# A change to a kernel

A Trainium2 kernel in raw Bass. Each change is traced through the code before it is run; then its result is given, and at the end why.

## The inputs

From the reference program:

~~~python
D_MODEL = 1024
BATCH = 1
SEQ = 1024
DEPTH = 1
GRID_W = 64
EPS = 1e-6
SSD_HEADS = 16
SSD_HEADDIM = 64
D_SSD = SSD_HEADS * SSD_HEADDIM
SSD_GROUPS = 4
SSD_HPG = SSD_HEADS // SSD_GROUPS
SSD_STATE = 128
SSD_CHUNK = 128
CONV_W = 5
D_XBC = D_SSD + 2 * SSD_GROUPS * SSD_STATE
NA_HEADS = 16
NA_HEADDIM = 64
D_NA = NA_HEADS * NA_HEADDIM
NA_KH = 8
NA_KW = 16
NA_QB = 16
NA_KB = NA_QB + NA_KW
PEER_HEADS = 8
PEER_NKEYS = 128
PEER_EXPERTS = PEER_NKEYS * PEER_NKEYS
PEER_TOPK = 16
PEER_DKEY = 256
PEER_DHALF = PEER_DKEY // 2
PEER_CHUNK = 128
IN_SIZES = (D_SSD, D_XBC, SSD_HEADS, SSD_HEADS, 3 * D_NA, D_MODEL, D_MODEL)
D_IN = sum(IN_SIZES)
IN_OFFSETS = [int(o) for o in np.cumsum(IN_SIZES)[:-1]]
kernel_name = "hybrid_ssd_natten_peer_block"
_drawn_inputs = setup_inputs
def setup_inputs(seed: int = 0) -> dict:
    key = jax.random.key(seed)
    ks = jax.random.split(key, 32)
    f32 = jnp.float32
    nrm = lambda k, shape, s: jax.random.normal(k, shape, f32) * s
    dt0 = jnp.exp(jax.random.uniform(ks[8], (DEPTH, 2, SSD_HEADS), f32) * (np.log(0.1) - np.log(0.001)) + np.log(0.001))
    dt_bias = dt0 + jnp.log(-jnp.expm1(-dt0))
    a_log = jnp.log(jax.random.uniform(ks[9], (DEPTH, 2, SSD_HEADS), f32, 1.0, 16.0))
    return {
        "x": nrm(ks[0], (BATCH, SEQ, D_MODEL), 1.0),
        "c": nrm(ks[1], (BATCH, D_MODEL), 1.0),
        "w_ada": nrm(ks[2], (DEPTH, D_MODEL, 6 * D_MODEL), D_MODEL ** -0.5),
        "b_ada": nrm(ks[3], (DEPTH, 6 * D_MODEL), 0.01),
        "norm1_g": 1.0 + nrm(ks[4], (DEPTH, D_MODEL), 0.05),
        "w_in": nrm(ks[5], (DEPTH, D_MODEL, D_IN), D_MODEL ** -0.5),
        "conv_w": nrm(ks[6], (DEPTH, CONV_W, D_XBC), CONV_W ** -0.5),
        "conv_b": nrm(ks[7], (DEPTH, D_XBC), 0.01),
        "dt_bias_f": dt_bias[:, 0],
        "dt_bias_b": dt_bias[:, 1],
        "a_log_f": a_log[:, 0],
        "a_log_b": a_log[:, 1],
        "d_skip": 1.0 + nrm(ks[10], (DEPTH, SSD_HEADS), 0.1),
        "ssd_norm_g": 1.0 + nrm(ks[11], (DEPTH, D_SSD), 0.05),
        "w_ssd_br": nrm(ks[12], (DEPTH, D_SSD, D_MODEL), D_SSD ** -0.5),
        "na_rpb": nrm(ks[13], (DEPTH, NA_HEADS, 2 * NA_KH - 1, 2 * NA_KW - 1), 0.1),
        "w_na_br": nrm(ks[14], (DEPTH, D_NA, D_MODEL), D_NA ** -0.5),
        "w_out": nrm(ks[15], (DEPTH, D_MODEL, D_MODEL), D_MODEL ** -0.5),
        "norm2_g": 1.0 + nrm(ks[16], (DEPTH, D_MODEL), 0.05),
        "peer_wq": nrm(ks[17], (DEPTH, D_MODEL, PEER_HEADS * PEER_DKEY), D_MODEL ** -0.5),
        "peer_keys": nrm(ks[18], (DEPTH, 2, PEER_NKEYS, PEER_DHALF), PEER_DHALF ** -0.5),
        "peer_u": nrm(ks[19], (DEPTH, PEER_EXPERTS, D_MODEL), D_MODEL ** -0.5),
        "peer_v": nrm(ks[20], (DEPTH, PEER_EXPERTS, D_MODEL), PEER_HEADS ** -0.5),
        "final_g": 1.0 + nrm(ks[21], (D_MODEL,), 0.05),
    }
def setup_inputs(seed=0):
    import zlib
    import numpy as np
    out = dict(_drawn_inputs(seed))
    spreads = {}
    factors = {'b_ada': 3.12, 'conv_b': 6.682, 'd_skip': 4.704, 'ssd_norm_g': 2.842, 'na_rpb': 4.343}
    for name, (base, spread) in spreads.items():
        noise = np.random.default_rng([zlib.crc32(name.encode()), seed]).standard_normal(out[name].shape)
        drawn = base * np.exp(spread * noise) if base else spread * noise
        out[name] = __import__('jax').numpy.asarray(drawn.astype(out[name].dtype))
    for name, factor in factors.items():
        out[name] = (out[name] * factor).astype(out[name].dtype)
    return out
~~~

## The kernel

This version passes the check below. Parts that the changes do not touch are left out, as marked.

~~~python
import numpy as np
import concourse.bass as bass
from concourse import mybir
from contextlib import ExitStack
P = 128
SEQ, DM = 1024, 1024
TT = SEQ // P
KD = DM // P
HALF = 512
GRID_W, GRID_H = 64, SEQ // 64
EPS = 1e-6
SSD_HEADS, HEADDIM, GROUPS, HPG, STATE = 16, 64, 4, 4, 128
# ... lines 13 to 15 left out
NA_HEADS, NA_KH, NA_KW = 16, 8, 16
PAIRS = NA_HEADS // 2
# ... lines 18 to 21 left out
MODS = 6 * DM
BIAS_ROWS, BIAS_COLS = 17, 128
BIAS_PAD = 48
PAD_ROWS = (BIAS_ROWS + 1) // 2
SLOTS = 16
MASKED = -1.0e30
PEER_HEADS, NKEYS, TOPK, DHALF = 8, 128, 16, 128
QW = PEER_HEADS * 2 * DHALF
PICKS = PEER_HEADS * TOPK
LOWEST = -3.0e38
EARLY = 2
SOON = 2
LATE_BLOCKS = 6 + 2 + 2 + QW // HALF
def build_program(nc, a, out):
    f32, f32r = mybir.dt.float32, mybir.dt.float32r
    def scratch(name, shape):
        return nc.dram_tensor(name, shape, f32).ap()
    mod_scr = scratch("mod_scr", [MODS])
    rpb_scr = scratch("rpb_scr", [NA_HEADS, BIAS_ROWS, GRID_W, GRID_W])
    rpm_scr = scratch("rpm_scr", [PAIRS, P, SLOTS * GRID_W])
    n1_scr = scratch("n1_scr", [TT - EARLY, P, DM])
    qk_scr = scratch("qk_scr", [2 * DM, SEQ])
    zg_scr = scratch("zg_scr", [3, SEQ, DM])
    v_scr = scratch("v_scr", [PAIRS, P, TT, P])
    y_scr = scratch("y_scr", [SEQ, DM])
    h_scr = scratch("h_scr", [SEQ, DM])
    w_scr = scratch("w_scr", [2, P, KD, HALF])
    kept_scr = scratch("kept_scr", [LATE_BLOCKS, P, KD, HALF])
# ... lines 50 to 54 left out
    late_ssd = (x_scr, state_scr, bc_scr, tab_scr, mask_scr)
    w_in = a["w_in"][0].rearrange("(k p) n -> p k n", p=P)
    top = ExitStack()
    with top:
        def opener(ctx):
            def sb(name, shape, dt=f32):
                return ctx.enter_context(nc.sbuf_tensor(name, shape, dt))
            return sb
# ... lines 63 to 68 stand in the diff
            return held[-1]
        def retire_semaphores():
# ... lines 71 to 73 left out
        sb = opener(top)
        ident = sb("ident", [P, P])
        y_rstd = sb("y_rstd", [P, TT])
        mid = ExitStack()
        with mid:
# ... lines 79 to 83 left out
            ones = sbm("ones", [P, P])
            X = sbm("X", [P, TT, DM])
            BT = sbm("BT", [P, GROUPS, SEQ])
            CT = sbm("CT", [P, GROUPS, SEQ])
            dt = sbm("dt", [P, TT, 2 * SSD_HEADS])
            dA = sbm("dA", [P, TT, 2 * SSD_HEADS])
            front = ExitStack()
            with front:
                n1 = [opener(front)(f"n1_{part}", [P, KD, SEQ], f32r) for part in ("hi", "lo")]
                cT = opener(front)("cT", [P, KD])
                consts = (ident, upto, since, after, before, ones)
                ahead = [sem("b_wx0"), sem("b_wx1")], sem("b_small"), sem("b_hi"), sem("b_lo"), sem("b_xmm")
                ps_x0 = banks(front, "ps_x0", 2)
                split_room = ExitStack()
# ... lines 98 to 109 stand in the diff
    gates = [w_in[:, :, COL_GATES + c * HALF:COL_GATES + (c + 1) * HALF] for c in range(4)]
    gates += [w_in[:, :, COL_Z + c * HALF:COL_Z + (c + 1) * HALF] for c in range(2)]
    return (gates + [columns("w_ssd_br", c) for c in range(2)] + [columns("w_na_br", c) for c in range(2)]
            + [columns("peer_wq", c) for c in range(QW // HALF)])
def ahead_buffers(CT):
    small = CT[:, 2, :]
    w_first = [CT[:, b, :].rearrange("p (k n) -> p k n", k=KD) for b in range(2)]
    w_dt = small[:, P:P + 2 * SSD_HEADS * KD].rearrange("p (k n) -> p k n", k=KD)
    at = P + 2 * SSD_HEADS * KD
    return w_first, small[0:(CONV_W + 1) * XBC_BLOCKS, 0:P], w_dt, small[:, at:at + 2 * SSD_HEADS], small[:, at + 2 * SSD_HEADS:at + 4 * SSD_HEADS]
def stage_condition(nc, a, opener, banks, sem, consts, xs, whole, CT, w_in, n1, cT, n1_scr, ahead, ps_x0, x_order):
    ALU, ACT = mybir.AluOpType, mybir.ActivationFunctionType
    ident, upto, since, after, before, ones = consts
    ROWS = 3 * KD
# ... lines 124 to 126 left out
    with ctx:
        sb = opener(ctx)
# ... lines 129 to 131 left out
        cols = sb("colsA", [P, ROWS])
# ... lines 133 to 135 left out
        sumsq = sb("sumsqA", [P, TT])
# ... lines 137 to 141 left out
        s_ada = [sem(f"a_ada{k}") for k in range(KD)]
# ... lines 143 to 145 left out
        sq_done, mean_done, sqrt_done, rstd_done, scaled, mods_done, gain_done, tr_done, ev_act, ev_dve = (
            sem("a_sq"), sem("a_mean"), sem("a_sqrt"), sem("a_rstd"), sem("a_scaled"), sem("a_mods"), sem("a_gain"),
            sem("a_tr"), sem("a_evact"), sem("a_evdve"))
# ... lines 149 to 156 left out
        with nc.Block() as block:
# ... lines 158 to 265 left out
            def _(pe):
# ... lines 267 to 269 left out
                nc.tensor.transpose(ps_c[:, KD:KD + ROWS], rows[:, :], ident[0:ROWS, 0:ROWS]).then_inc(cps_done, 1)
                pe.wait_ge(const_zero, 6)
                pe.wait_ge(scaled, TT)
                for k in range(KD + 3):
# ... lines 274 to 285 left out
                    if q >= 0:
# ... lines 287 to 290 left out
                        for h in range(2):
# ... lines 292 to 298 stand in the diff
    RW, RS = 2, 2
# ... lines 300 to 308 left out
    PLACES, STAGED = KD + KH, 4
# ... lines 310 to 312 left out
    RA = 3
    EARLY_SPLITS = 6
    ctx = ExitStack()
    with ctx:
# ... lines 317 to 337 left out
        with ExitStack() as room:
# ... lines 339 to 342 left out
            bias = sb("bias", [P, 2, SLOTS, GRID_W])
# ... lines 344 to 353 left out
        ps_z0 = banks(ctx, "ps_z0", 1)
# ... lines 355 to 360 left out
        dt_mm, dtT_done, dt_act = sem("b_dtmm"), sem("b_dtT"), sem("b_dtact")
# ... lines 362 to 370 stand in the diff
        mask_zero, mask_done, bias_done = sem("q_mz"), sem("q_md"), sem("q_bd")
# ... lines 372 to 390 left out
        with nc.Block() as block:
            @block.sync
            def _(sp):
# ... lines 394 to 417 left out
                for m, (n, t) in enumerate(items):
# ... lines 419 to 429 left out
                    dst, src = zg_scr[what % 3, t * P:(t + 1) * P, half * HALF:(half + 1) * HALF], staged[:, m % STAGED, :]
                    if what == 3:
                        dst = v_scr[half * PAIRS // 2:(half + 1) * PAIRS // 2, :, t, :].rearrange("r q n -> q r n")
                        src = src.rearrange("q (r n) -> q r n", n=P)
                    sp.dma_start(dst, src).then_inc(s_st[m % STAGED], 16)
# ... lines 435 to 437 left out
                for b in range(QK_BLOCKS):
# ... lines 439 to 442 left out
                    sp.dma_start(qk_scr[b * P:(b + 1) * P, :], row[:, b % 2, :]).then_inc(s_row[b % 2], 16)
                    if b >= 1 and b - 1 + RA < QK_BLOCKS:
                        sp.wait_ge(ada_mm, b)
                        load_ada(b - 1 + RA)
                sp.wait_ge(rows_done, 1)
# ... lines 448 to 456 stand in the diff
                nc.gpsimd.memset(padded[:, :, 0:2], 0.0).then_inc(edge_done, 1)
                nc.gpsimd.memset(padded[:, :, SEQ + 2:SEQ + 4], 0.0).then_inc(edge_done, 1)
                for half, r0 in enumerate((0, PAD_ROWS)):
# ... lines 460 to 466 left out
                    for r in range(rows):
                        line = bias_pad[:, r, :]
                        skewed = bass.AP(line.tensor, line.offset + BIAS_PAD + NA_KW - 1, [list(line.ap[0]), [-1, GRID_W], [1, GRID_W]])
                        pool.dma_start(rpb_scr[:, r0 + r, :, :], skewed).then_inc(s_padw, 16)
# ... lines 471 to 679 left out
            def _(pe):
# ... lines 681 to 733 left out
                for b in range(QK_BLOCKS):
                    pe.wait_ge(q_lo, b + 1)
                    pe.wait_ge(q_row, b - 1) if b >= 2 else pe.wait_ge(x_ev, LAST + b)
                    for half in range(2):
                        cols = slice(half * HALF, (half + 1) * HALF)
# ... lines 739 to 747 left out
                nc.tensor.transpose(ps_rows[0:MB, 0:P], mod_cols[:, :], ident[:, :]).then_inc(rows_ps, 1)
def exact_products(nc, bank, stationary, moving, ks):
    for k in ks:
# ... lines 751 to 757 stand in the diff
    UNITS = SOON * GROUPS
    x_scr, state_scr, bc_scr, tab_scr, mask_scr = late_ssd
    TAB = TT * H
    AHEAD = 5
    ctx = ExitStack()
    with ctx:
        sb = opener(ctx)
        tabs = sb("tabs", [P, 6, TT, H])
        w_state = sb("w_state", [P, 2, TT, H])
        Bt = sb("Bt", [P, TT, GROUPS * STATE])
        back = sb("back", [P, SOON + 2, DM])
        fwd = sb("fwd", [P, SOON + 2, DM])
        d_skip = sb("d_skip", [P, H])
        xb_state = sb("xb_state", [P, 2, DM])
        tmp = sb("tmpD", [P, DM])
        x_dt = sb("x_dt", [P, SOON, 2, DM])
        xf_state = sb("xf_state", [P, 2, DM])
        rhs = sb("rhsD", [P, 2, 2, HPG, P])
        E = sb("E", [P, AHEAD, HPG, P])
        cb = sb("cb", [P, 2, 2, P])
        M = sb("M", [P, 2, 2, HPG, P])
# ... lines 779 to 785 stand in the diff
        ps_off = banks(ctx, "ps_off", 1)
        ps_st = banks(ctx, "ps_st", 2)
# ... lines 788 to 790 left out
        s_z = [sem("d_z0"), sem("d_z1")]
        bt_mm, bt_ev = sem("d_btmm"), sem("d_btev")
        xb_done, bst_mm, bst_done, zero_done = sem("d_xb"), sem("d_bstmm"), sem("d_bst"), sem("d_zero")
        rhs_done, a_mm, e_done, cb_mm, cb_done, m_done, y_mm, y_done = (
            sem("d_rhs"), sem("d_amm"), sem("d_e"), sem("d_cbmm"), sem("d_cb"), sem("d_m"), sem("d_ymm"), sem("d_y"))
# ... lines 796 to 804 stand in the diff
            return t.unsqueeze(2).broadcast_to([P, n, w])
        def heads(t):
            return t.rearrange("p (h e) -> p h e", e=HEADDIM)
        with nc.Block() as block:
            @block.sync
            def _(sp):
# ... lines 811 to 822 stand in the diff
                        sp.wait_ge(bst_done, TT - 1 - c)
                    keep_state(c, 1, back, s_back)
                    sp.dma_start(x_scr[c * P:(c + 1) * P, :], X[:, c, :]).then_inc(s_late, 16)
                for c in range(SOON, TT):
                    for i, src in enumerate((BT, CT)):
                        sp.dma_start(bc_scr[c, i, :, :].rearrange("p (g n) -> p g n", n=P), src[:, :, c * P:(c + 1) * P]).then_inc(s_late, 16)
                sp.wait_ge(tab_exp, 1)
                for d in range(2):
                    sp.dma_start(tab_scr[:, :, d * H:(d + 1) * H].rearrange("c p n -> p c n"), tabs[:, d, :, :]).then_inc(s_late, 16)
                for c in range(SOON, TT):
                    sp.wait_ge(fwd_done, c)
# ... lines 834 to 843 stand in the diff
                    sp.wait_ge(s_fwd[i], 16 * (TT - SOON) // 2)
            @block.gpsimd
            def _(pool):
                nc.gpsimd.memset(back[:, place(TT - 1), :], 0.0).then_inc(zero_done, 1)
                nc.gpsimd.memset(fwd[:, 0, :], 0.0).then_inc(zero_done, 1)
                def scale_x(c):
                    for d in range(2):
                        nc.gpsimd.tensor_tensor(heads(x_dt[:, c, d, :]), heads(X[:, c, :]), by_head(dt[:, c, d * H:(d + 1) * H]),
                                                ALU.mult).then_inc(xdt_done, 1)
                    nc.gpsimd.tensor_tensor(heads(Y[:, c, :]), heads(X[:, c, :]), by_head(d_skip[:, :]), ALU.mult).then_inc(skip_done, 1)
                def scale_back(n):
                    c = TT - 1 - n
                    if n >= 2:
                        pool.wait_ge(bst_mm, n - 1)
                    nc.gpsimd.tensor_tensor(heads(xb_state[:, n % 2, :]), heads(X[:, c, :]), by_head(w_state[:, 1, c, :]), ALU.mult).then_inc(xb_done, 1)
# ... lines 859 to 874 left out
            def _(act):
                def build_rhs(u):
                    c, g = divmod(u, GROUPS)
                    if u >= 2:
                        act.wait_ge(a_mm, u - 1)
                    for d, mask in ((0, upto), (1, since)):
                        for h in range(HPG):
# ... lines 882 to 896 stand in the diff
                    act.wait_ge(a_mm, u + 1)
                    if u >= AHEAD:
                        act.wait_ge(m_done, u - AHEAD + 1)
# ... lines 900 to 910 stand in the diff
                for d in range(2):
                    nc.vector.tensor_tensor(w_state[:, d, :, :], tabs[:, 2 + d, :, :], dt[:, :, d * H:(d + 1) * H], ALU.mult).then_inc(w_done, 1)
                v.wait_ge(zero_done, 2)
                for n in range(TT - 1):
# ... lines 915 to 919 left out
                    v.wait_ge(bst_mm, n + 1)
                    if SOON <= c - 1 < TT - 2:
                        v.wait_ge(s_back[(c - 1) % 2], 16 * ((TT - c) // 2))
                    nc.vector.tensor_tensor(back[:, place(c - 1), :], tmp[:, :], scan_banks[n % 2][:, :], ALU.add).then_inc(bst_done, 1)
# ... lines 924 to 946 left out
                for u in range(UNITS):
# ... lines 948 to 956 left out
                    nc.vector.tensor_tensor(off[:, u % 2, :, :].rearrange("p d (h e) -> p d h e", e=HEADDIM),
                                            ps_off[:, :].rearrange("p (d h e) -> p d h e", d=2, e=HEADDIM),
                                            tabs[:, 0:2, c, g * HPG:(g + 1) * HPG].unsqueeze(3).broadcast_to([P, 2, HPG, HEADDIM]),
# ... lines 960 to 965 left out
                        forward(u)
# ... lines 967 to 976 stand in the diff
                    nc.tensor.matmul(ps_a[0][:, i * TAB:(i + 1) * TAB], mat[:, :], dA[:, :, d * H:(d + 1) * H], start=True, stop=True)
                for d in range(2):
                    last = nc.tensor.matmul(ps_a[1][:, d * TAB:(d + 1) * TAB], ones[:, :], dA[:, :, d * H:(d + 1) * H], start=True, stop=True)
# ... lines 980 to 987 left out
                def states(c, x_src, dst, done):
# ... lines 989 to 991 left out
                    last.then_inc(done, 1)
# ... lines 993 to 1027 left out
                for u in range(UNITS):
# ... lines 1029 to 1050 left out
                    for d in range(2):
                        nc.tensor.matmul(y, ident[:, :], off[:, u % 2, d, :], start=(d == 0), stop=False)
                    pe.wait_ge(m_done, u + 1)
                    pe.wait_ge(xdt_done, 2 * (c + 1))
                    for h in range(HPG):
                        hc = slice(g * GP + h * HEADDIM, g * GP + (h + 1) * HEADDIM)
                        for d in range(2):
# ... lines 1058 to 1064 stand in the diff
    GRAIN_HEADS = 2
    GRAIN = GRAIN_HEADS * TOPK
# ... lines 1067 to 1069 left out
    QUADS = 4
    QUAD = P // QUADS
    BATCHES = GRAIN // QUADS
    RT, RW, RG, RS, RQ, SETS, MIX, RP = 2, 2, 2, 3, 2, 3, 2, 3
    LANE_BANKS = 3
    ctx = ExitStack()
    with ctx:
        sb = opener(ctx)
        keysT = sb("keysT", [P, 2, P])
        g_cols = sb("g_cols", [P, KD])
# ... lines 1080 to 1087 left out
        ring = sb("ring", [P, (RU + RV) * DM])
# ... lines 1089 to 1094 left out
        iota_i = sb("iota_i", [P, TOPK], u32)
        iota16 = sb("iota16", [P, TOPK])
# ... lines 1097 to 1120 left out
        tok = sb("tok", [P, RT, DM])
        gin = sb("gin", [P, RG, HALF])
        st_room = sb("st", [P, (RS + RQ) * HALF])
        st = st_room[:, 0:RS * HALF].rearrange("p (r n) -> p r n", r=RS)
# ... lines 1125 to 1132 left out
        ystat = sb("ystat", [P, 2])
# ... lines 1134 to 1141 left out
        s_tok = [sem(f"p_tok{r}") for r in range(RT)]
        s_gin = [sem(f"p_gin{r}") for r in range(RG)]
        s_gst = [sem(f"p_gst{r}") for r in range(RS)]
        s_in = [sem(f"p_in{r}") for r in range(SETS)]
        s_xin = [sem(f"p_x{r}") for r in range(MIX)]
# ... lines 1147 to 1152 stand in the diff
        half_done = sem("c_half")
        s_lead, s_core = [sem("e_lead0"), sem("e_lead1")], [sem("e_core0"), sem("e_core1")]
        d_scaled, d_cb = sem("e_scaled"), sem("e_cb")
        d_rhs, d_dec, d_e, d_m, d_off, d_offr, d_y, d_yr, d_gated, d_sq, d_mean, d_root, d_rstd = (
# ... lines 1157 to 1162 left out
        iota_done, zero_done, n2_held, n2_moved, topk_done = sem("f_iota"), sem("f_zero"), sem("f_n2held"), sem("f_n2moved"), sem("f_topk")
# ... lines 1164 to 1170 left out
        PASSES = tuple((t, t + 1) for t in range(0, TT, 2))
        ROWS = [tuple(range(2 * p[0], 2 * p[-1] + 2)) for p in PASSES]
        KEY0 = [first_row[rows[0]] // 2 * 2 for rows in ROWS]
        KEYS = [-(-(first_row[rows[-1]] + NA_KH - k0) // 2) for rows, k0 in zip(ROWS, KEY0)]
        BIAS0 = [min(slot0[r] for r in rows) for rows in ROWS]
        BIASES = [max(slot0[r] for r in rows) + NA_KH - b0 for rows, b0 in zip(ROWS, BIAS0)]
        def buffers(a_pass):
            base = ring if a_pass == 0 else lane
            at, views = 0, []
            nr, nk = len(ROWS[a_pass]), KEYS[a_pass]
            for shape in ((RP, nk * P), (RP, nr, P), (RP, nk, P), (RP, BIASES[a_pass], GRID_W), (2, 4, P), (2, HEADDIM)):
                n = 1
                for d in shape:
                    n *= d
                v = base[:, at:at + n]
                views.append(v.rearrange("p (a b) -> p a b", a=shape[0]) if len(shape) == 2 else
                             v.rearrange("p (a b c) -> p a b c", a=shape[0], b=shape[1]))
                at += n
            return views
        ATT = [buffers(p) for p in range(len(PASSES))]
        SH, GP = SSD_HEADS, HPG * HEADDIM
        GATED = {1: (2, 3, 4), 2: (5, 6, 7), 3: ()}
        def late_buffers():
            at, views = 0, []
            for n in (DM, 2 * DM, 2 * GROUPS * STATE, 4 * DM, MIX * DM, 4 * P, 2 * P, 2 * HPG * P, 2 * HPG * P, 2 * P):
                views.append(lane[:, at:at + n])
                at += n
# ... lines 1198 to 1384 left out
        def load_tok(sp, g):
# ... lines 1386 to 1388 left out
            sp.dma_start(tok[:, g % RT, :], y_scr[t * P:(t + 1) * P, :]).then_inc(s_tok[g % RT], 16)
        def load_gin(sp, g):
# ... lines 1391 to 1393 left out
            sp.dma_start(gin[:, g % RG, :], zg_scr[1 if what == "ssd" else 2, t * P:(t + 1) * P, c * HALF:(c + 1) * HALF]).then_inc(s_gin[g % RG], 16)
        def load_n1(sp, n):
# ... lines 1396 to 1398 left out
                sp.wait_ge(p_mm, number[set_last[f - SETS]] + 1)
# ... lines 1400 to 1425 stand in the diff
            if i == 0:
                sp.wait_ge(p_mm, last_before[t // 2] + 1)
                sp.dma_start(masks, mask_scr).then_inc(lead, 16)
            else:
                sp.wait_ge(d_scaled, 3 * (t - SOON))
# ... lines 1431 to 1669 left out
        def dve_recur(v, kind, t, g):
# ... lines 1671 to 1699 left out
            elif kind == "send":
                v.wait_ge(d_yr, (k + 1) * GROUPS)
                v.wait_ge(p_act, evac_at[JOBS.index(("mul", "gate", 5, t))][1])
                nc.vector.tensor_tensor(y, y, z_late[:, i, :], ALU.mult).then_inc(d_gated, 1)
            elif kind == "smean":
                v.wait_ge(d_sq, k + 1)
                s = ystat[:, k % 2:k % 2 + 1]
                nc.vector.tensor_scalar(s, s, 1.0 / DM, EPS, ALU.mult, ALU.add).then_inc(d_mean, 1)
            elif kind == "srstd":
                v.wait_ge(d_root, k + 1)
                nc.vector.reciprocal(y_rstd[:, t:t + 1], ystat[:, k % 2:k % 2 + 1]).then_inc(d_rstd, 1)
        RECUR = ("sload", "srhs", "sx", "sdec", "soff", "sy", "send", "smean", "sroot", "srstd")
        def pe_scores(pe, a_pass, u):
            kT, qd = ATT[a_pass][0:2]
            rows, g0 = ROWS[a_pass], UNITS_BEFORE[a_pass]
# ... lines 1715 to 1717 left out
            if u == 0:
                pe.wait_ge(zeroed, a_pass + 1)
                if a_pass:
# ... lines 1721 to 1727 stand in the diff
            nc.tensor.matmul(scores_bank(a_pass, u), qd[:, p % RP, i, :], kT[:, p % RP, k0:k0 + HALF], start=True, stop=True).then_inc(qk_done, 1)
        def pe_attend(pe, n, part):
            a_pass, it = JOBS[n][1:]
            kT, qd, V, bias, PT, raw = ATT[a_pass]
            rows, g0, units = ROWS[a_pass], UNITS_BEFORE[a_pass], ALL_UNITS[a_pass]
            nr, nk = len(rows), KEYS[a_pass]
            held = 2 if a_pass == 0 else 1
            if part == 0 and it < units and (a_pass == 0 or it == 0):
                pe_scores(pe, a_pass, it)
# ... lines 1737 to 1742 stand in the diff
                b0, odd = divmod(first_row[rows[i]] - KEY0[a_pass], 2)
                terms = [(slice(0, P), b, b0 + b) for b in range(odd, 4)]
                if odd:
                    terms = [(slice(GRID_W, P), 0, b0)] + terms + [(slice(0, GRID_W), 0, b0 + 4)]
# ... lines 1747 to 1820 left out
        def act_job(act, n):
# ... lines 1822 to 1859 left out
            else:
# ... lines 1861 to 1876 left out
                nc.scalar.activation(st[:, k % RS, :], bank, ACT.Sigmoid).then_inc(p_act, 1)
        dve_links = [0]
        def dve_attend(v, n):
            a_pass, it = JOBS[n][1:]
            kT, qd, V, bias, PT, raw = ATT[a_pass]
# ... lines 1882 to 1884 left out
            if a_pass == 0 and 0 <= u < units:
# ... lines 1886 to 1888 left out
                nc.vector.tensor_copy(PT[:, u % 2, :, :], turned_bank(a_pass, u).rearrange("p (b n) -> p b n", b=4)).then_inc(pt_ev, 1)
            u = it
# ... lines 1891 to 1896 stand in the diff
                nc.vector.tensor_tensor_reduce(out=probs[:, u % RS, GRID_W:], in0=scores_bank(a_pass, u),
                                               in1=bias[:, p % RP, s0:s0 + NA_KH, :].rearrange("p s c -> p (s c)"), scale=1.0, scalar=-LOWEST,
                                               op0=ALU.add, op1=ALU.min, accum_out=nmax[:, u % 2:u % 2 + 1]).then_inc(s_read, 1)
            u = it - 1
            if 0 <= u < units:
# ... lines 1902 to 1904 left out
                nc.vector.reciprocal(rinv[:, u % 4:u % 4 + 1], rsum[:, u % 4:u % 4 + 1]).then_inc(rinv_done, 1)
# ... lines 1906 to 1909 left out
        def dve_job(v, n):
            kind = JOBS[n][0]
            if kind == "open":
                a_pass = JOBS[n][1]
                qd = ATT[a_pass][1]
# ... lines 1915 to 1946 left out
            if n in number and evac_at[n][0]:
# ... lines 1948 to 1956 left out
                elif what == "out":
                    dve_link(v, nc.vector.tensor_tensor(prod[:, :], bank, gate1[:, c * HALF:(c + 1) * HALF], ALU.mult))
                    v.wait_ge(s_xin[t % MIX], 16 * (t // MIX + 1))
                    nc.vector.tensor_tensor(part, part, prod[:, :], ALU.add).then_inc(p_dve, 1)
                else:
# ... lines 1962 to 1967 left out
                    else:
                        if t >= SOON:
                            v.wait_ge(d_rstd, t - SOON + 1)
                        dve_link(v, nc.vector.scalar_tensor_tensor(out=prod[:, :], in0=bank, scalar=y_rstd[:, t:t + 1], in1=gin[:, g % RG, :],
                                                                   op0=ALU.mult, op1=ALU.mult))
                        nc.vector.tensor_tensor(part, part, prod[:, :], ALU.add).then_inc(p_dve, 1)
        with nc.Block() as block:
            @block.sync
            def _(sp):
                sp_job(sp, 0)
                for n in range(1, FIRST2):
                    sp_job(sp, n)
# ... lines 1980 to 1985 stand in the diff
                        load_block(sp, 0)
# ... lines 1987 to 1990 left out
                    if n == pair_ahead(7):
                        sp.dma_start(gate1[:, :], mod_scr[2 * DM:3 * DM].partition_broadcast(P)).then_inc(s_rows, 16)
                        sp.dma_start(shift2[:, :], mod_scr[3 * DM:4 * DM].partition_broadcast(P)).then_inc(s_rows, 16)
                        sp.dma_start(gain2[:, :], mod_scr[4 * DM:5 * DM].partition_broadcast(P)).then_inc(s_rows, 16)
                        sp.dma_start(small[:, 0:DM], a["norm2_g"][0].partition_broadcast(P)).then_inc(s_rows, 16)
                        sp.dma_start(gate2[:, :], mod_scr[5 * DM:6 * DM].partition_broadcast(P)).then_inc(s_end_rows, 16)
                        sp.dma_start(final_g[:, :], a["final_g"].partition_broadcast(P)).then_inc(s_end_rows, 16)
            @block.gpsimd
            def _(pool):
                nc.gpsimd.iota(iota_i[:, :], pattern=[[1, TOPK]], base=0, channel_multiplier=0).then_inc(iota_done, 1)
                nc.gpsimd.memset(spread[:, :, :], 0.0).then_inc(zero_done, 1)
                pool.wait_ge(s_rows, 64)
                for c in range(2):
                    blk = blocks.index(("out", c))
                    pool.wait_ge(s_w[blk % RW], 16 * (blk // RW + 1))
                    nc.gpsimd.tensor_tensor(scaled_out[:, c, :, :], w[:, blk % RW, :, :], gate1[:, c * HALF:(c + 1) * HALF].unsqueeze(1).broadcast_to([P, KD, HALF]),
# ... lines 2007 to 2026 stand in the diff
            def _(pe):
                for n in range(FIRST2):
                    for part in range(pe_parts(n)):
                        pe_job(pe, n, part)
                    if n == CLOSE_AT[0]:
# ... lines 2032 to 2034 left out
                        nc.tensor.transpose(ps_turn[:, 2 * P:2 * P + KD], small[0:KD, DM:DM + P], ident[0:KD, 0:KD]).then_inc(small_mm, 1)
# ... lines 2036 to 2392 left out
~~~

## The check

Each version is built for the chip and then run in the instruction-level simulator with its race detector on. The run must end, and the outputs must be finite and agree with the reference within bounds. A version can fail by a data race, a semaphore race, a deadlock, NaN or inf, wrong values, a read of memory that it has not written, or a refusal by the build. The simulator fills memory that was never written with NaN and refuses most reads of bytes that still belong to an earlier tile.

## Change 1, to the kernel above

~~~diff
--- before.py
+++ after.py
@@ -63,6 +63,8 @@
         def banks(ctx, name, n):
             return ctx.enter_context(nc.psum_tensor(name, [P, n * HALF], f32))
         stored = nc.alloc_semaphore(name="out_stored")
+        y_kept = nc.alloc_semaphore(name="y_kept")
+        rows_kept = [nc.alloc_semaphore(name=f"qk_rows_kept{i}") for i in range(2)], nc.alloc_semaphore(name="mod_rows_kept")
         held = []
         def sem(name):
             held.append(nc.alloc_semaphore(name=name))
@@ -98,12 +100,12 @@
                 x_order = [[opener(split_room)(f"w_x_{part}{i}", [P, KD, P], f32r) for part in ("hi", "lo")] for i in range(2)]
                 stage_condition(nc, a, opener, banks, sem, consts, X, BT, CT, w_in, n1, cT, n1_scr, ahead, ps_x0, x_order)
                 stage_front(nc, a, opener, banks, sem, w_in, ident, ones, n1, cT, X, BT, CT, dt, dA, rpb_scr, zg_scr, v_scr, qk_scr, mod_scr, rpm_scr, kept_scr,
-                            ahead, ps_x0, x_order, split_room)
+                            ahead, ps_x0, x_order, split_room, rows_kept)
             retire_semaphores()
-            stage_ssd(nc, a, opener, banks, sem, consts, X, BT, CT, dt, dA, zg_scr, y_rstd, y_scr, late_ssd)
+            stage_ssd(nc, a, opener, banks, sem, consts, X, BT, CT, dt, dA, zg_scr, y_scr, late_ssd, y_kept, rows_kept)
         retire_semaphores()
         stage_tail(nc, a, opener, banks, sem, ident, mod_scr, rpm_scr, n1_scr, qk_scr, zg_scr, v_scr, y_scr, h_scr, w_scr, kept_scr, w_in,
-                   y_rstd, late_ssd, out, stored)
+                   y_rstd, late_ssd, y_kept, out, stored)
 def late_weights(a, w_in):
     def columns(name, c):
         return a[name][0].rearrange("(k p) n -> p k n", p=P)[:, :, c * HALF:(c + 1) * HALF]
@@ -292,7 +294,7 @@
                             last = exact_products(nc, ps_x0[:, h * HALF:(h + 1) * HALF], lambda part, i: x_order[0][part][:, i, :],
                                                   lambda part, i: n1[part][:, i, h * HALF:(h + 1) * HALF], [q])
                 last.then_inc(x_mm, 1)
-def stage_front(nc, a, opener, banks, sem, w_in, ident, ones, n1, cT, X, BT, CT, dt, dA, rpb_scr, zg_scr, v_scr, qk_scr, mod_scr, rpm_scr, kept_scr, ahead, ps_x0, x_order, split_room):
+def stage_front(nc, a, opener, banks, sem, w_in, ident, ones, n1, cT, X, BT, CT, dt, dA, rpb_scr, zg_scr, v_scr, qk_scr, mod_scr, rpm_scr, kept_scr, ahead, ps_x0, x_order, split_room, rows_kept):
     f32r = mybir.dt.float32r
     ALU, ACT = mybir.AluOpType, mybir.ActivationFunctionType
     NH2 = 2 * SSD_HEADS
@@ -362,9 +364,10 @@
         s_wz = [sem("z_w0"), sem("z_w1")]
         s_st = [sem(f"z_st{i}") for i in range(STAGED)]
         z_hi, z_lo, z_used, z_mm, z_act = sem("z_hi"), sem("z_lo"), sem("z_used"), sem("z_mm"), sem("z_act")
-        s_ada, s_modw = [sem(f"q_ada{i}") for i in range(RA)], sem("q_modw")
+        s_ada = [sem(f"q_ada{i}") for i in range(RA)]
+        s_row, s_modw = rows_kept
         ada_sum, ada_mm, cols_done, rows_ps, rows_done = sem("q_adasum"), sem("q_adamm"), sem("q_cols"), sem("q_rowsps"), sem("q_rows")
-        s_wqk, s_row = [sem("q_w0"), sem("q_w1")], [sem("q_row0"), sem("q_row1")]
+        s_wqk = [sem("q_w0"), sem("q_w1")]
         q_hi, q_lo, q_mm, q_row = sem("q_hi"), sem("q_lo"), sem("q_mm"), sem("q_row")
         s_kept_w = sem("b_keptw")
         s_bias, s_kept = [sem("q_bias0"), sem("q_bias1")], [sem("q_kept0"), sem("q_kept1")]
@@ -448,9 +451,6 @@
                 sp.dma_start(mod_scr[2 * DM:].rearrange("(r p) -> r p", p=P), mod_rows[:, :]).then_inc(s_modw, 16)
                 for r in range(STAGED):
                     sp.wait_ge(s_st[r], 16 * len(range(r, len(items), STAGED)))
-                sp.wait_ge(s_modw, 32)
-                for i in range(2):
-                    sp.wait_ge(s_row[i], 16 * KD)
                 sp.wait_ge(s_kept_w, 16 * LATE_BLOCKS)
             @block.gpsimd
             def _(pool):
@@ -751,7 +751,7 @@
         for n, (left, right) in enumerate(((0, 0), (0, 1), (1, 0))):
             last = nc.tensor.matmul(bank, stationary(left, k), moving(right, k), start=(k == 0 and n == 0), stop=(k == KD - 1 and n == 2))
     return last
-def stage_ssd(nc, a, opener, banks, sem, consts, X, BT, CT, dt, dA, zg_scr, y_rstd, y_scr, late_ssd):
+def stage_ssd(nc, a, opener, banks, sem, consts, X, BT, CT, dt, dA, zg_scr, y_scr, late_ssd, y_kept, rows_kept):
     ALU, ACT = mybir.AluOpType, mybir.ActivationFunctionType
     ident, upto, since, after, before, ones = consts
     H, GP = SSD_HEADS, HPG * HEADDIM
@@ -779,7 +779,6 @@
         off = sb("off", [P, 2, 2, GP])
         Y = sb("Y", [P, SOON, DM])
         z = sb("z", [P, 2, DM])
-        sumsq = sb("sumsqD", [P, SOON])
         ps_a = [banks(ctx, f"ps_a{i}", 1) for i in range(2)]
         ps_cb = banks(ctx, "ps_cb", 1)
         ps_y = banks(ctx, "ps_y", 2)
@@ -796,9 +795,9 @@
         off_mm, off_read, skip_done, xdt_done, xf_done, fst_mm, fwd_done, faded, bfaded, gated = (
             sem("d_offmm"), sem("d_offread"), sem("d_skipped"), sem("d_xdt"), sem("d_xf"), sem("d_fstmm"),
             sem("d_fwd"), sem("d_faded"), sem("d_bfaded"), sem("d_gated"))
-        s_y, s_late = sem("d_ykept"), sem("d_late")
+        s_late = sem("d_late")
+        s_row, s_modw = rows_kept
         s_back, s_fwd = [sem("d_back0"), sem("d_back1")], [sem("d_fwd0"), sem("d_fwd1")]
-        summed, sq_done, rs_done = sem("d_summed"), sem("d_sq"), sem("d_rs")
         def place(c):
             return c if c < SOON else SOON + c % 2
         def by_head(t, n=H, w=HEADDIM):
@@ -811,12 +810,13 @@
                 def keep_state(c, d, state, kept):
                     sp.dma_start(state_scr[c, d, :, :], state[:, place(c), :]).then_inc(kept[c % 2], 16)
                 sp.dma_start(d_skip[:, :], a["d_skip"][0].partition_broadcast(P)).then_inc(s_skip, 16)
-                for c in range(SOON):
-                    sp.dma_start(z[:, c, :], zg_scr[0, c * P:(c + 1) * P, :]).then_inc(s_z[c], 16)
                 sp.dma_start(tab_scr[:, :, 2 * H:4 * H].rearrange("c p n -> p c n"), dt[:, :, :]).then_inc(s_late, 16)
                 sp.dma_start(tab_scr[:, :, 4 * H:6 * H].rearrange("c p n -> p c n"), dA[:, :, :]).then_inc(s_late, 16)
                 for i, mask in enumerate((upto, since, after, before)):
                     sp.dma_start(mask_scr[:, i, :], mask[:, :]).then_inc(s_late, 16)
+                sp.wait_ge(s_modw, 32)
+                for c in range(SOON):
+                    sp.dma_start(z[:, c, :], zg_scr[0, c * P:(c + 1) * P, :]).then_inc(s_z[c], 16)
                 sp.wait_ge(zero_done, 1)
                 for c in range(TT - 1, SOON - 1, -1):
                     if c < TT - 1:
@@ -834,10 +834,9 @@
                     keep_state(c, 0, fwd, s_fwd)
                     if c == SOON + 1:
                         sp.wait_ge(gated, 1)
-                        sp.dma_start(y_scr[0:P, :], X[:, 0, :]).then_inc(s_y, 16)
+                        sp.dma_start(y_scr[0:P, :], X[:, 0, :]).then_inc(y_kept, 16)
                 sp.wait_ge(gated, SOON)
-                sp.dma_start(y_scr[P:2 * P, :], X[:, 1, :]).then_inc(s_y, 16)
-                sp.wait_ge(s_y, 16 * SOON)
+                sp.dma_start(y_scr[P:2 * P, :], X[:, 1, :]).then_inc(y_kept, 16)
                 sp.wait_ge(s_late, 16 * (8 + 3 * (TT - SOON)))
                 for i in range(2):
                     sp.wait_ge(s_back[i], 16 * (TT - SOON) // 2)
@@ -882,15 +881,14 @@
                             col = d * H + g * HPG + h
                             last = nc.scalar.activation(rhs[:, u % 2, d, h, :], mask[:, :], ACT.Copy, scale=dA[:, c, col:col + 1])
                     last.then_inc(rhs_done, 1)
-                def square_sum(c):
-                    act.wait_ge(gated, c + 1)
-                    nc.scalar.activation(z[:, c % 2, :], X[:, c, :], ACT.Square, accum_out=sumsq[:, c:c + 1]).then_inc(summed, 1)
                 act.wait_ge(tab_mm, 1)
                 nc.scalar.activation(tabs[:, 0:4, :, :].rearrange("p k c h -> p (k c h)"), ps_a[0][:, :], ACT.Exp).then_inc(tab_exp, 1)
                 nc.scalar.activation(tabs[:, 4:6, :, :].rearrange("p k c h -> p (k c h)"), ps_a[1][:, 0:2 * TAB], ACT.Exp).then_inc(tab_exp, 1)
                 for n in range(TT):
                     act.wait_ge(bt_mm, n + 1)
                     nc.scalar.activation(Bt[:, TT - 1 - n, :], turn_banks[n % 2][:, :], ACT.Copy).then_inc(bt_ev, 1)
+                for i in range(2):
+                    act.wait_ge(s_row[i], 16 * KD)
                 build_rhs(0)
                 build_rhs(1)
                 for u in range(UNITS):
@@ -900,11 +898,6 @@
                     nc.scalar.activation(E[:, u % AHEAD, :, :].rearrange("p h l -> p (h l)"), ps_a[u % 2][:, :], ACT.Exp).then_inc(e_done, 1)
                     if u + 2 < UNITS:
                         build_rhs(u + 2)
-                    if u % GROUPS == 2 and u >= GROUPS:
-                        square_sum(u // GROUPS - 1)
-                square_sum(SOON - 1)
-                act.wait_ge(rs_done, 1)
-                nc.scalar.activation(y_rstd[:, 0:SOON], y_rstd[:, 0:SOON], ACT.Sqrt).then_inc(sq_done, 1)
             @block.vector
             def _(v):
                 v.wait_ge(tab_exp, 2)
@@ -967,10 +960,6 @@
                     if u:
                         add_up(u - 1)
                 add_up(UNITS - 1)
-                v.wait_ge(summed, SOON)
-                nc.vector.tensor_scalar(y_rstd[:, 0:SOON], sumsq[:, :], 1.0 / DM, EPS, ALU.mult, ALU.add).then_inc(rs_done, 1)
-                v.wait_ge(sq_done, 1)
-                nc.vector.reciprocal(y_rstd[:, 0:SOON], y_rstd[:, 0:SOON]).then_inc(rs_done, 1)
             @block.tensor
             def _(pe):
                 for i, (mat, d) in enumerate(((upto, 0), (since, 1), (after, 0), (before, 1))):
@@ -1058,7 +1047,7 @@
                             last = nc.tensor.matmul(y[:, h * HEADDIM:(h + 1) * HEADDIM], M[:, u % 2, d, h, :], x_dt[:, c, d, hc],
                                                     start=False, stop=(d == 1 and h == HPG - 1))
                     last.then_inc(y_mm, 1)
-def stage_tail(nc, a, opener, banks, sem, ident, mod_scr, rpm_scr, n1_scr, qk_scr, zg_scr, v_scr, y_scr, h_scr, w_scr, kept_scr, w_in, y_rstd, late_ssd, out, s_out):
+def stage_tail(nc, a, opener, banks, sem, ident, mod_scr, rpm_scr, n1_scr, qk_scr, zg_scr, v_scr, y_scr, h_scr, w_scr, kept_scr, w_in, y_rstd, late_ssd, y_kept, out, s_out):
     u32, bf16 = mybir.dt.uint32, mybir.dt.bfloat16
     ALU, ACT, AX = mybir.AluOpType, mybir.ActivationFunctionType, mybir.AxisListType
     RU, RV, RI = 6, 12, 2
@@ -1147,6 +1136,8 @@
         s_keep = [sem(f"p_keep{r}") for r in range(MIX)]
         p_mean, p_root, p_norm, p_chain = sem("p_mean"), sem("p_root"), sem("p_norm"), sem("p_chain")
         s_pair = [sem(f"c_pair{r}") for r in range(RP)]
+        s_side = [sem(f"c_side{r}") for r in range(RP)]
+        y_squared, y_mean, y_root, y_scaled = sem("y_squared"), sem("y_mean"), sem("y_root"), sem("y_scaled")
         zeroed, qk_done, s_read, exp_done_a, pt_mm, pt_ev, pv_done, raw_done, fin_mm, o_done, rinv_done, ends_done = (
             sem("c_zeroed"), sem("c_qk"), sem("c_sread"), sem("c_exp"), sem("c_ptmm"), sem("c_ptev"), sem("c_pv"), sem("c_raw"), sem("c_fin"),
             sem("c_o"), sem("c_rinv"), sem("c_ends"))
@@ -1400,26 +1391,35 @@
             sp.dma_start(inT[:, f % SETS, :, :], n1_scr[t - EARLY, :, :].rearrange("p (k n) -> p k n", n=P)).then_inc(s_in[f % SETS], 16)
         def pair_loads(a_pass, p):
             return a_pass * len(range(p % RP, PAIRS, RP)) + p // RP + 1
-        def load_pair(sp, a_pass, p):
+        def load_pair_keys(sp, a_pass, p):
             kT, qd, V, bias, PT, raw = ATT[a_pass]
             rows, nk, done = ROWS[a_pass], KEYS[a_pass], s_pair[p % RP]
             k0 = KEY0[a_pass] * GRID_W
-            cols = slice(p * P, (p + 1) * P)
             for hh in range(2):
                 part = slice(hh * HEADDIM, (hh + 1) * HEADDIM)
                 src = qk_scr[p * P + hh * HEADDIM:p * P + (hh + 1) * HEADDIM, rows[0] * GRID_W:(rows[-1] + 1) * GRID_W]
                 sp.dma_start(qd[part, p % RP, :, hh * GRID_W:(hh + 1) * GRID_W], src.rearrange("d (r q) -> d r q", q=GRID_W)).then_inc(done, 16)
             sp.dma_start(kT[:, p % RP, :], qk_scr[DM + p * P:DM + (p + 1) * P, k0:k0 + nk * P]).then_inc(done, 16)
+        def load_pair_values(sp, a_pass, p):
+            kT, qd, V, bias, PT, raw = ATT[a_pass]
+            nk, done = KEYS[a_pass], s_side[p % RP]
             sp.dma_start(V[:, p % RP, :, :], v_scr[p, :, KEY0[a_pass] // 2:KEY0[a_pass] // 2 + nk, :]).then_inc(done, 16)
             sp.dma_start(bias[:, p % RP, :, :], rpm_scr[p, :, :].rearrange("q (s k) -> q s k", s=SLOTS)[:, BIAS0[a_pass]:BIAS0[a_pass] + BIASES[a_pass], :]).then_inc(done, 16)
+        def load_pair(sp, a_pass, p):
+            load_pair_keys(sp, a_pass, p)
+            load_pair_values(sp, a_pass, p)
         def pair_ahead(p):
             return OPEN_AT[0] + 1 + (p - RP + 1) * len(ROWS[0]) - 1 + 3
         def sp_start_att(sp, a_pass):
             if a_pass:
                 sp.wait_ge(p_mm, last_before[a_pass] + 1)
                 sp.wait_ge(d_gated, 2 * a_pass)
-            for p in range(RP):
-                load_pair(sp, a_pass, p)
+                for p in range(RP):
+                    load_pair(sp, a_pass, p)
+            else:
+                load_pair_keys(sp, a_pass, 0)
+                for p in range(1, RP):
+                    load_pair(sp, a_pass, p)
         def load_late(sp, t):
             i, rows = t % 2, slice(t * P, (t + 1) * P)
             lead, core = s_lead[i], s_core[i]
@@ -1721,7 +1721,7 @@
                     for b in range(LANE_BANKS):
                         evac_wait(pe, last_before[a_pass] - b)
             if i == 0:
-                pe.wait_ge(s_pair[p % RP], 80 * pair_loads(a_pass, p))
+                pe.wait_ge(s_pair[p % RP], 48 * pair_loads(a_pass, p))
             if u >= held:
                 pe.wait_ge(s_read, g0 + u - held + 1)
             k0 = (first_row[rows[i]] - KEY0[a_pass]) * GRID_W
@@ -1737,6 +1737,8 @@
             u = it - 3
             if part == 1 and 0 <= u < units:
                 p, i = divmod(u, nr)
+                if i == 0:
+                    pe.wait_ge(s_side[p % RP], 32 * pair_loads(a_pass, p))
                 pe.wait_ge(pt_ev, g0 + u + 1)
                 if u >= held:
                     pe.wait_ge(raw_done, g0 + u - held + 1)
@@ -1891,6 +1893,8 @@
             if u < units:
                 p, i = divmod(u, nr)
                 g, s0 = g0 + u, slot0[rows[i]] - BIAS0[a_pass]
+                if i == 0:
+                    v.wait_ge(s_side[p % RP], 32 * pair_loads(a_pass, p))
                 v.wait_ge(qk_done, g + 1)
                 if u >= RS:
                     v.wait_ge(pt_mm, g - RS + 1)
@@ -1980,6 +1984,7 @@
                     if n == pair_ahead(4):
                         sp.dma_start(small[0:KD, DM:DM + P], a["ssd_norm_g"][0].rearrange("(k p) -> k p", p=P)).then_inc(s_small, 16)
                         sp.dma_start(small[:, DM + P:DM + 3 * P].rearrange("p (z d) -> p z d", z=2), a["peer_keys"][0].rearrange("z n d -> n z d")).then_inc(s_small, 16)
+                        sp.wait_ge(y_kept, 16 * SOON)
                         for g in range(RT):
                             load_tok(sp, g)
                     if n == pair_ahead(5):
@@ -2007,20 +2012,32 @@
                                             ALU.mult).then_inc(out_scaled, 1)
             @block.scalar
             def _(act):
+                load_pair_values(act, 0, 0)
                 for n in range(FIRST2):
                     act_job(act, n)
                     if n == CLOSE_AT[0]:
                         act.wait_ge(small_mm, 1)
                         nc.scalar.activation(keysT[:, :, :], ps_turn[:, 0:2 * P].rearrange("p (z n) -> p z n", z=2), ACT.Copy)
                         nc.scalar.activation(g_cols[:, :], ps_turn[:, 2 * P:2 * P + KD], ACT.Copy).then_inc(small_ev, 1)
+                        for t in range(SOON):
+                            act.wait_ge(s_tok[t], 16)
+                            nc.scalar.activation(st[:, 0:2, :].rearrange("p r n -> p (r n)"), tok[:, t, :], ACT.Square, accum_out=ystat[:, t:t + 1]).then_inc(y_squared, 1)
+                            act.wait_ge(y_squared, t + 1)
+                        act.wait_ge(y_mean, 1)
+                        nc.scalar.activation(y_rstd[:, 0:SOON], y_rstd[:, 0:SOON], ACT.Sqrt).then_inc(y_root, 1)
                         act.wait_ge(small_ev, 1)
             @block.vector
             def _(v):
-                v.wait_ge(iota_done, 1)
-                nc.vector.tensor_copy(iota16[:, :], iota_i[:, :])
                 for n in range(FIRST2):
                     dve_job(v, n)
                     if n == CLOSE_AT[0]:
+                        v.wait_ge(iota_done, 1)
+                        nc.vector.tensor_copy(iota16[:, :], iota_i[:, :])
+                        v.wait_ge(y_squared, SOON)
+                        nc.vector.tensor_scalar(y_rstd[:, 0:SOON], ystat[:, :], 1.0 / DM, EPS, ALU.mult, ALU.add).then_inc(y_mean, 1)
+                        v.wait_ge(y_root, 1)
+                        nc.vector.reciprocal(y_rstd[:, 0:SOON], y_rstd[:, 0:SOON]).then_inc(y_scaled, 1)
+                        v.wait_ge(y_scaled, 1)
                         v.wait_ge(s_rows, 64)
                         nc.vector.scalar_tensor_tensor(out=gain2[:, :], in0=gain2[:, :], scalar=1.0, in1=small[:, 0:DM], op0=ALU.add, op1=ALU.mult).then_inc(gain_done, 1)
             @block.tensor
~~~

### Trace

1. The hunks, in order.
 - Allocator: adds `y_kept`, two `qk_rows_kept`, and `mod_rows_kept`, all outside `held`. Signatures follow.
 - Front: `s_row` and `s_modw` become these, and their closing waits go.
 - SSD: drops `sumsqD`, `s_y`, `summed`, `sq_done`, `rs_done` and the y_rstd work. The z loads move behind `s_modw >= 32`. ACT waits `s_row` before `build_rhs`. The y stores increment `y_kept` with no closing wait.
 - Tail: adds `s_side[3]` and four `y_*` semaphores, and splits `load_pair`. ACT issues pair 0's V and bias. PE waits 48 for keys; PE and DVE wait 32 on the side.
 - Tail, continued: a `y_kept` wait precedes `load_tok`. Squares, mean, root and reciprocal run at `CLOSE_AT[0]`, and the `iota16` copy moves there.

2. Counts on the moved semaphores. For b = 0, 1, 7, 15, `s_row[b % 2]` gains 16. Sixteen blocks give 8 × 16 = 128 on each, which is `16 * KD`. `s_modw` has a visible store of `mod_scr[2*DM:]`; the removed wait already asked for 32, and the new one does too. `retire_semaphores()` between the stages works on `held`, and the new names are allocated directly, so a late increment cannot meet a clear there.

3. Is qk_scr or mod_scr read before it has landed? The readers are in the tail. ACT passes `s_row[i] >= 128` and SP passes `s_modw >= 32` inside the SSD block, before that block ends and the tail block begins. A full count means the data has landed, which closes both DRAM tensors.

4. Do SSD tensors overwrite `row` or `mod_rows` while their stores still read them?
 - SSD byte offsets per partition: tabs 0, w_state 3072, Bt 4096, back 20480, fwd 36864, d_skip 53248, xb_state 53312, tmp 61504, x_dt 65600, xf_state 81984, rhs 90176, E 98368, cb 108608, M 110656, off 118848, Y 122944, z 131136, end 139328.
 - Front holds n1 in 0..65536, then cT and 16384 bytes of w_x up to 81952.
 - Thus tabs, Bt, back, fwd, xb_state and nearly all of tmp cover n1, not `row`.
 - rhs is written by ACT after both `s_row` waits, E follows in ACT order, and z waits for `s_modw`.
 - xf_state, cb, off and Y have writers on other engines. The declarations of `row` and `mod_rows` are left out, so no overlap is shown. This stays a risk.

5. The z loads now wait on a store issued in the front stage, whose source was complete before issue (`rows_done`). No cycle arises. `s_z[c]` still gets 16 for c = 0 and 1, into distinct slots.

6. Removed SSD work: the ACT `square_sum` destroyed z and read X. With it gone, X[:, 0] and X[:, 1] are read by the stores after `gated` 1 and 2. The visible users of `summed`, `sq_done` and `rs_done` are all removed. The ACT waits that go with them (`gated`, `rs_done`) guarded only removed instructions.

7. The last y store may still read X[:, 1, :] when `mid` is freed.
 - X begins after the mask constants; five matrices of 512 bytes put X[:, 1] about 6656..10752 above y_rstd.
 - Tail has keysT 1024 and g_cols 32 there, then eight omitted lines before the ring. If the broadcast rows lie there, their loads come at `pair_ahead(7)`, after SP's `y_kept >= 32` at `pair_ahead(4)`.
 - The ring's pair loads, or `small`, would be unprotected if placed there. The printed lines do not give that placement. Later SP waits on `s_late` and `s_fwd` do not order this store, because the DMAs they count were issued before it. A second open layout risk.

8. y_scr: two stores give 16 + 16 = 32, and SP waits `16 * SOON` = 32 before loading tok 0 and 1. This closes the DRAM read-after-write. Late rows use their own path.

9. Pair semaphores. Keys make two qd DMAs and one kT, 48. Values make V and bias, 32.
 - Pass 0, p = 0: ACT issues 32 on `s_side[0]`, SP issues 48 on `s_pair[0]`; waits are 48 and 32.
 - p = 3: `pair_loads` = 2, waits 96 and 64.
 - Pass 1, p = 0: len(range(0, 8, 3)) = 3, so load 4, waits 192 and 128. Pass 1, p = 7: 3 + 2 + 1 = 6, waits 288 and 192; slot 1 has 3 loads per pass, which matches.
 - Could pair 3's increments satisfy pair 0's wait? They refill the V slot pair 0 reads, so the existing slot-free wait must follow pair 0's consumers; that wait line is left out.

10. Consumers of the side data: DVE waits `s_side` before `bias[:, p % RP, ...]` at i == 0, and PE waits it before attending with V at i == 0. QK uses only qd and kT, covered by 48. Both DMAs started by ACT are plain copies, legal on that queue.

11. The y_rstd chain. ACT waits `s_tok[t] >= 16` and squares tok[t] into `st[:, 0:2]`: 1024 elements each, contiguous, with ystat column t. It waits `y_squared` t + 1 before reusing st. DVE waits 2, writes y_rstd[:, 0:2], `y_mean` 1; ACT waits, takes Sqrt, `y_root` 1; DVE waits, takes the reciprocal and waits `y_scaled`. The skill's vector-engine page warns that a same-engine read-after-write needs a semaphore; each link has one. The same formula and constants remain.

12. Can that chain hang? ACT needs `small_mm` from PE at the close job and tok from SP at pair 4, neither of which awaits y_rstd. DVE waits for ACT, which awaits only `y_mean`. The order is acyclic.

13. tok slot reuse: might a later write overwrite tok[0] during the Square? Its guard is left out; a guard on a later ACT or DVE evacuation would order it. Other writers of st before the first close are attention leftovers or later sigmoid jobs; block 0 is loaded only around pair 5, so no gate staging is visible earlier.

14. iota16: pool writes iota_i, DVE copies at the first close after `iota_done`. Its purpose is top-k selection, after attention pass 0; no printed reader precedes it. ystat's later recurrence use follows on ACT behind its `y_squared` and `y_mean` waits, and on DVE behind its `y_squared` and `y_root` waits. The new semaphore total cannot be formed.

15. Weighing: nothing printed fails. The riskiest new access is the tail's write over freed X while the second y store drains; `sp.wait_ge(y_kept, 16 * SOON)` closes it for everything loaded later, and `row`'s reuse is guarded by the ACT `s_row` waits. If it fails, a data race from those layouts is the likely form. A pass is expected.

Verdict before the run: it passes the check (chance of passing: 69 in 100).

### Result

The version passed the check. It also gave the right result on a Trainium2 chip.

## Why change 1 passed

A near version read memory that it had not written, or went out of bounds:

~~~text
RuntimeError: Attempt to read data for sbuf tensor ring (id: 111) accessed memory that's potentially conflicting with
  - first_pair (line 63, 
~~~

From that version to this one (the hunks that bear on the fault; 8 others are left out):

~~~diff
--- before.py
+++ after.py
@@ -756,18 +752,5 @@
             last = nc.tensor.matmul(bank, stationary(left, k), moving(right, k), start=(k == 0 and n == 0), stop=(k == KD - 1 and n == 2))
     return last
-def load_first_pair(sp, room, qk_scr, v_scr, rpm_scr, done):
-    kT, qd, V, bias = first_pair_parts(room)
-    for hh in range(2):
-        part = slice(hh * HEADDIM, (hh + 1) * HEADDIM)
-        src = qk_scr[part, 0:FIRST_ROWS * GRID_W].rearrange("d (r q) -> d r q", q=GRID_W)
-        sp.dma_start(qd[part, :, hh * GRID_W:(hh + 1) * GRID_W], src).then_inc(done, 16)
-    sp.dma_start(kT, qk_scr[DM:DM + P, 0:FIRST_KEYS * P]).then_inc(done, 16)
-    sp.dma_start(V, v_scr[0, :, 0:FIRST_KEYS, :]).then_inc(done, 16)
-    sp.dma_start(bias, rpm_scr[0, :, :].rearrange("q (s k) -> q s k", s=SLOTS)[:, FIRST_BIAS0:FIRST_BIAS0 + FIRST_BIASES, :]).then_inc(done, 16)
-def first_pair_parts(room):
-    n = FIRST_KEYS * P
-    return (room[:, 0:n], room[:, n:2 * n].rearrange("p (a b) -> p a b", a=FIRST_ROWS), room[:, 2 * n:3 * n].rearrange("p (a b) -> p a b", a=FIRST_KEYS),
-            room[:, 3 * n:PAIR_ROOM].rearrange("p (a b) -> p a b", a=FIRST_BIASES))
-def stage_ssd(nc, a, opener, banks, sem, consts, X, BT, CT, dt, dA, zg_scr, qk_scr, v_scr, rpm_scr, y_scr, late_ssd, y_kept, pair_loaded, rows_kept):
+def stage_ssd(nc, a, opener, banks, sem, consts, X, BT, CT, dt, dA, zg_scr, y_scr, late_ssd, y_kept, rows_kept):
     ALU, ACT = mybir.AluOpType, mybir.ActivationFunctionType
     ident, upto, since, after, before, ones = consts
@@ -779,8 +762,5 @@
     ctx = ExitStack()
     with ctx:
-        with ExitStack() as room:
-            xb_state = opener(room)("xb_state", [P, 2, DM])
         sb = opener(ctx)
-        first_pair = sb("first_pair", [P, PAIR_ROOM])
         tabs = sb("tabs", [P, 6, TT, H])
         w_state = sb("w_state", [P, 2, TT, H])
@@ -855,8 +836,4 @@
                         sp.wait_ge(gated, 1)
                         sp.dma_start(y_scr[0:P, :], X[:, 0, :]).then_inc(y_kept, 16)
-                        sp.wait_ge(bst_mm, TT - 1)
-                        for i in range(2):
-                            sp.wait_ge(s_row[i], 16 * KD)
-                        load_first_pair(sp, first_pair, qk_scr, v_scr, rpm_scr, pair_loaded)
                 sp.wait_ge(gated, SOON)
                 sp.dma_start(y_scr[P:2 * P, :], X[:, 1, :]).then_inc(y_kept, 16)
@@ -1085,5 +1062,4 @@
     RT, RW, RG, RS, RQ, SETS, MIX, RP = 2, 2, 2, 3, 2, 3, 2, 3
     LANE_BANKS = 3
-    PAIR_AT = (4 * TT * DM // 4 + 2 * GROUPS * SEQ + 2 * TT * 2 * SSD_HEADS + 5 * P) - (2 * P + KD + 5 * DM + 2 * QW)
     ctx = ExitStack()
     with ctx:
@@ -1160,5 +1136,6 @@
         s_keep = [sem(f"p_keep{r}") for r in range(MIX)]
         p_mean, p_root, p_norm, p_chain = sem("p_mean"), sem("p_root"), sem("p_norm"), sem("p_chain")
-        s_pair = [pair_loaded] + [sem(f"c_pair{r}") for r in range(1, RP)]
+        s_pair = [sem(f"c_pair{r}") for r in range(RP)]
+        s_side = [sem(f"c_side{r}") for r in range(RP)]
         y_squared, y_mean, y_root, y_scaled = sem("y_squared"), sem("y_mean"), sem("y_root"), sem("y_scaled")
         zeroed, qk_done, s_read, exp_done_a, pt_mm, pt_ev, pv_done, raw_done, fin_mm, o_done, rinv_done, ends_done = (
@@ -1202,14 +1179,5 @@
                 at += n
             return views
-        def first_buffers():
-            assert (len(ROWS[0]), KEYS[0], BIAS0[0], BIASES[0], KEY0[0]) == (FIRST_ROWS, FIRST_KEYS, FIRST_BIAS0, FIRST_BIASES, 0)
-            at, n = PAIR_AT + RP * PAIR_ROOM, FIRST_KEYS * P
-            room = ring[:, PAIR_AT:at].rearrange("p (r n) -> p r n", r=RP)
-            return [room[:, :, 0:n], room[:, :, n:2 * n].rearrange("p r (a b) -> p r a b", a=FIRST_ROWS),
-                    room[:, :, 2 * n:3 * n].rearrange("p r (a b) -> p r a b", a=FIRST_KEYS),
-                    room[:, :, 3 * n:PAIR_ROOM].rearrange("p r (a b) -> p r a b", a=FIRST_BIASES),
-                    ring[:, at:at + 8 * P].rearrange("p (a b c) -> p a b c", a=2, b=4),
-                    ring[:, at + 8 * P:at + 8 * P + 2 * HEADDIM].rearrange("p (a b) -> p a b", a=2)]
-        ATT = [first_buffers()] + [buffers(p) for p in range(1, len(PASSES))]
+        ATT = [buffers(p) for p in range(len(PASSES))]
         SH, GP = SSD_HEADS, HPG * HEADDIM
         GATED = {1: (2, 3, 4), 2: (5, 6, 7), 3: ()}
@@ -1424,9 +1392,8 @@
         def pair_loads(a_pass, p):
             return a_pass * len(range(p % RP, PAIRS, RP)) + p // RP + 1
-        def load_pair(sp, a_pass, p):
+        def load_pair_keys(sp, a_pass, p):
             kT, qd, V, bias, PT, raw = ATT[a_pass]
             rows, nk, done = ROWS[a_pass], KEYS[a_pass], s_pair[p % RP]
             k0 = KEY0[a_pass] * GRID_W
-            cols = slice(p * P, (p + 1) * P)
             for hh in range(2):
                 part = slice(hh * HEADDIM, (hh + 1) * HEADDIM)
@@ -1434,6 +1401,12 @@
                 sp.dma_start(qd[part, p % RP, :, hh * GRID_W:(hh + 1) * GRID_W], src.rearrange("d (r q) -> d r q", q=GRID_W)).then_inc(done, 16)
             sp.dma_start(kT[:, p % RP, :], qk_scr[DM + p * P:DM + (p + 1) * P, k0:k0 + nk * P]).then_inc(done, 16)
+        def load_pair_values(sp, a_pass, p):
+            kT, qd, V, bias, PT, raw = ATT[a_pass]
+            nk, done = KEYS[a_pass], s_side[p % RP]
             sp.dma_start(V[:, p % RP, :, :], v_scr[p, :, KEY0[a_pass] // 2:KEY0[a_pass] // 2 + nk, :]).then_inc(done, 16)
             sp.dma_start(bias[:, p % RP, :, :], rpm_scr[p, :, :].rearrange("q (s k) -> q s k", s=SLOTS)[:, BIAS0[a_pass]:BIAS0[a_pass] + BIASES[a_pass], :]).then_inc(done, 16)
+        def load_pair(sp, a_pass, p):
+            load_pair_keys(sp, a_pass, p)
+            load_pair_values(sp, a_pass, p)
         def pair_ahead(p):
             return OPEN_AT[0] + 1 + (p - RP + 1) * len(ROWS[0]) - 1 + 3
@@ -1442,6 +1415,10 @@
                 sp.wait_ge(p_mm, last_before[a_pass] + 1)
                 sp.wait_ge(d_gated, 2 * a_pass)
-            for p in range(0 if a_pass else 1, RP):
-                load_pair(sp, a_pass, p)
+                for p in range(RP):
+                    load_pair(sp, a_pass, p)
+            else:
+                load_pair_keys(sp, a_pass, 0)
+                for p in range(1, RP):
+                    load_pair(sp, a_pass, p)
         def load_late(sp, t):
             i, rows = t % 2, slice(t * P, (t + 1) * P)
@@ -2032,4 +2013,5 @@
             @block.scalar
             def _(act):
+                load_pair_values(act, 0, 0)
                 for n in range(FIRST2):
                     act_job(act, n)
~~~

The delicate place is pair 0, the first data that the tail's attention needs. In the passing version its bytes are written under the name that later reads them. `load_pair_keys(sp, a_pass, 0)` on SP and `load_pair_values(act, 0, 0)` on ACT store through `ATT[a_pass]`, whose pass-0 views are cut from `ring`. Keys count 3 × 16 = 48 on `s_pair`; V and bias count 2 × 16 = 32 on `s_side`. PE waits for 48 before the scores, DVE for 32 before the bias, and PE for 32 before using V.

The near version issued the five loads in the SSD stage, into `first_pair`, and let the tail read those addresses as `ring[:, PAIR_AT:at]`, with no load under `ring` for pair 0. The message names both: a read of `ring` that conflicts with `first_pair`. The reading instruction is not printed; it is likely an attention read of pair 0. The deciding rule comes from the check and its message: most reads of bytes that still belong to an earlier tensor are refused.

The early store of y also holds. `sp.wait_ge(y_kept, 16 * SOON)` needs 32, the sum of two stores, before `load_tok`.

The trace in hindsight. Steps 9 and 10 decided it: loads, increments and waits match for pair 0 (48 and 32) and for pass 1, p = 7 (288 and 192). They never asked under which tensor name pair 0 is written and read, which is what broke the near version.

Step 12, "which awaits only `y_mean`", holds only for what ACT awaits from DVE among the printed lines added at the close: the step itself names `small_mm` and the tok loads, and ACT also waits on its own `y_squared` and `small_ev`. The order is still acyclic.

Steps 4, 7, 9 and 13 rested on left-out lines. The near version's `PAIR_AT` narrows step 7: it subtracts 2P + KD + 5 DM + 2 QW = 9480 floats, so `ring` likely starts at 37920 bytes, beyond X[:, 1]'s end at 10752. The pass leaves no detected fault in steps 4 and 13.

To carry over. When a load is moved ahead of its stage, check that the bytes are written through the same tensor that later reads them, not only that the addresses agree. When one semaphore is split in two, recount each one's increments and find a wait before every consumer.
